# A change to a kernel

A Trainium2 kernel in raw Bass. Each change is traced through the code before it is run; then its result is given, and at the end why.

## The inputs

From the reference program:

~~~python
D_MODEL = 1024
BATCH = 1
SEQ = 512
DEPTH = 2
CHUNK = 64
N_MIXERS = 2
HEAD_SIZE = 64
N_HEADS = D_MODEL // HEAD_SIZE
D_FF = 4 * D_MODEL
CONV_WIDTH = 3
D_DECAY_LORA = 64
D_AAA_LORA = 64
D_MV_LORA = 32
D_GATE_LORA = 160
N_CONV_LAYERS = (DEPTH + 1) // 2
N_RWKV_LAYERS = DEPTH // 2
N_VRES = max(N_RWKV_LAYERS - 1, 0)
N_MOD = 6
NORM_EPS = 1e-6
GN_EPS = 64e-5
DEPTH_2 = 1
N_MEM = 256
RET_HEADS = 4
RET_DV = D_MODEL // 2 // RET_HEADS
RET_DK = RET_DV // 2
RET_QK_W = RET_HEADS * RET_DK
RET_V_W = RET_HEADS * RET_DV
DIFF_HEADS = 4
DIFF_DH = D_MODEL // 2 // DIFF_HEADS // 2
DIFF_DV = 2 * DIFF_DH
DIFF_QK_W = DIFF_HEADS * 2 * DIFF_DH
DIFF_V_W = DIFF_HEADS * DIFF_DV
MIX_W = RET_V_W + DIFF_V_W
IN_COLS = 2 * RET_QK_W + 2 * RET_V_W + 2 * DIFF_QK_W + DIFF_V_W
XATTN_HEADS = 4
XATTN_DH = D_MODEL // XATTN_HEADS
D_FF_2 = ((8 * D_MODEL // 3 + 127) // 128) * 128
RET_CHUNK = 128
Q_BLOCK = 128
ROPE_BASE = 10000.0
EPS = 1e-6
_drawn_inputs = setup_inputs
def setup_inputs(seed=0):
    out = dict(first_inputs(seed))
    for name, value in second_inputs(seed + 1).items():
        if name != "x":
            out[name + "_2"] = value
    return out
def setup_inputs(seed=0):
    import zlib
    import numpy as np
    out = dict(_drawn_inputs(seed))
    spreads = {}
    factors = {'rw_w1': 8.0,
     'rw_w2': 8.0,
     'rw_a0': 6.881,
     'rw_a1': 6.792,
     'rw_a2': 6.791,
     'rw_k_k': 2.892,
     'rw_ln_w': 6.559,
     'rw_ln_b': 8.0,
     'ffn1_norm_2': 6.202,
     'mix_norm_2': 3.218,
     'ret_out_norm_2': 8.0,
     'diff_lq1_2': 4.721,
     'diff_lk1_2': 8.0,
     'diff_out_norm_2': 25.355,
     'xattn_norm_2': 8.0,
     'mem_norm_2': 8.0,
     'ffn2_norm_2': 21.338,
     'final_norm_2': 8.016}
    for name, (base, spread) in spreads.items():
        noise = np.random.default_rng([zlib.crc32(name.encode()), seed]).standard_normal(out[name].shape)
        drawn = base * np.exp(spread * noise) if base else spread * noise
        out[name] = __import__('jax').numpy.asarray(drawn.astype(out[name].dtype))
    for name, factor in factors.items():
        out[name] = (out[name] * factor).astype(out[name].dtype)
    return out
~~~

## The kernel

This version passes the check below. Parts that the changes do not touch are left out, as marked.

~~~python
from contextlib import ExitStack
import math
from concourse import mybir
F32 = mybir.dt.float32
F32R = mybir.dt.float32r
U32 = mybir.dt.uint32
ALU = mybir.AluOpType
ACT = mybir.ActivationFunctionType
AX = mybir.AxisListType.X
MUL, ADD, SUB, MAXO = ALU.mult, ALU.add, ALU.subtract, ALU.max
VECS = ["g00", "g01", "g10", "g11", "final_g", "cw0", "cw1", "cw2",
        "mu0", "mu1", "mu2", "mu3", "mu4", "mu5", "w0", "a0", "k_k", "k_a", "r_k", "ln_w", "ln_b",
        "ffn1_norm", "mix_norm", "xattn_norm", "mem_norm", "ffn2_norm", "final_norm",
# ... lines 14 to 19 stand in the diff
PROJ = [("cw_in", "e", 24, 8), ("cw_out", "m", 8, 8),
        ("mw1_0a", "g", 10, 8), ("mw2_0a", "s", 8, 10), ("mw1_0b", "m", 10, 8), ("mw2_0b", "s", 8, 10),
        ("mw1_0c", "m", 12, 8), ("mw2_0c", "m", 8, 12),
# ... lines 23 to 30 stand in the diff
KIND = {n: k for n, k, _, _ in PROJ}
BLOCKS = {n: nb for n, _, nb, _ in PROJ}
DEPTH_K = {n: kc for n, _, _, kc in PROJ}
WIDE = {"k": 8, "h": 4, "e": 8, "f": 6, "g": 4}
# ... lines 35 to 49 left out
def pieces():
    out = []
    for name, kind, nb, kc in PROJ:
        if kind == "s":
            out += [(name, "s", a, i, kc // 2) for a in range(nb // 2) for i in (END_ORDER if (name, a) == END else range(7))]
            continue
# ... lines 56 to 61 left out
WANT = pieces()
FIRST = {}
LAST = {}
for _u, _p in enumerate(WANT):
    FIRST.setdefault(_p[0], _u)
    LAST[_p[0]] = _u
HALT = FIRST["gw2"]
UNIT = {(_p[0], _p[2], _p[3]): _u for _u, _p in enumerate(WANT) if _p[1] == "s"}
def unit_of(v, i):
    return UNIT[WANT[v][0], WANT[v][2], i]
WHOLE = [u for n in ("da1", "ga1", "da2", "gb1") for u in range(FIRST[n], LAST[n] + 1)]
SPLIT = [u for u in range(len(WANT)) if u not in WHOLE]
SLOT = {u: (i - SPLIT.index(HALT)) % NSPLIT for i, u in enumerate(SPLIT)}
EARLIER = {u: SPLIT[i - NSPLIT] for i, u in enumerate(SPLIT) if i >= NSPLIT and not HALT <= u < HALT + NSPLIT}
POOLED = range(FIRST["w_in"] + 8, LAST["w_in"] + 1)
LOADS = []
RAW = {}
for _u, _p in enumerate(WANT):
    if _p[1] != "s":
        RAW[_u] = len(LOADS)
        LOADS.append((_u, None))
    elif _p[3] == 0:
# ... lines 84 to 95 stand in the diff
        return ("lo", unit_of(v, [0, 1, 4, 5, 6][q]))
    return ("used" if v in WHOLE else "lo", v)
TOKENS = [slice(0, 256), slice(256, 512)]
def steps(name):
    for u in range(FIRST[name], LAST[name] + 1):
        _, kind, a, k0, n = WANT[u]
# ... lines 102 to 117 left out
class Signals:
    def __init__(self, sems):
# ... lines 120 to 122 left out
        self.count = dict.fromkeys(sems, 0)
    def again(self):
        self.counted = True
        self.count = dict.fromkeys(self.sems, 0)
    def up(self, sem, *events, by=1):
        self.count[sem] += by
        for e in events:
            self.value[e] = (self.sems[sem], self.count[sem])
        return self.sems[sem], by
    def at(self, *event):
        return self.value[event] if self.counted else (None, 0)
class Waits:
# ... lines 135 to 137 left out
    def wait_ge(self, sem, value):
        if self.eng is not None and self.passed.get(sem.name, 0) < value:
            self.passed[sem.name] = value
            self.eng.wait_ge(sem, value)
class Counted:
    def then_inc(self, sem, by):
        return self
# ... lines 145 to 155 left out
        self.before = {}
# ... lines 157 to 164 left out
        earlier, self.before[b], self.place[key] = self.before.get(b), key, b
# ... lines 166 to 172 left out
        self.before[b] = self.before[b + 1] = key
# ... lines 174 to 185 left out
    part, at = ("a", j) if j < HALF else ("b", j - HALF)
# ... lines 187 to 194 left out
    at = [[] for _ in range(25)]
# ... lines 196 to 265 left out
def attention_order():
    at = [[] for _ in range(30)]
# ... lines 268 to 282 left out
    for hh in range(4):
        at[5 + 3 * hh].append(("vt", 20 + hh))
        at[DREAD[hh]] += [("dread", hh), ("store", "diff", hh)]
        at[DREAD[hh] + 1].append(("sum", "diff", hh))
# ... lines 287 to 292 left out
    at[13] = [("inverse", "ret")] + at[13] + [("spread", "ret", 0), ("spread", "ret", 1)]
    at[14] += [("spread", "ret", 2), ("spread", "ret", 3)]
    at[17] += [("root", "diff"), ("inverse", "diff")]
    at[18] = [("spread", "diff", hh) for hh in range(3)] + at[18] + [("out", 2)]
    at[19] += [("out", 3), ("out", 4), ("root", "last")]
    at[20] = [("inverse", "last")] + at[20] + [("out", 5), ("out", 6)]
# ... lines 299 to 310 left out
    at = [[] for _ in range(20)]
# ... lines 312 to 323 left out
RESIDUAL = {"cw_out": ("x0", "c", "m0"), "mw2_0a": ("c", "c2", None), "mw2_0b": ("c2", "c3", None), "mw2_0c": ("c3", "r", "r"),
            "w_o": ("back", "m", "m1"), "mw2_1a": ("m", "m2", None), "mw2_1b": ("m2", "m3", None), "mw2_1c": ("m3", "fg", "fg"),
            "f1d_a": ("f1", "f1b", None), "f1d_b": ("f1b", "at", "at"), "w_out": ("at", "xa", "xa"), "wo": ("xa", "f2", "f2"),
            "f2d_a": ("f2", "f2b", None), "f2d_b": ("f2b", "end", "end")}
GATE = {"cw_out": (0, 2), "mw2_0a": (0, 5), "mw2_0b": (0, 5), "mw2_0c": (0, 5), "w_o": (1, 2), "mw2_1a": (1, 5), "mw2_1b": (1, 5), "mw2_1c": (1, 5),
        "f1d_a": 0.5, "f1d_b": 0.5, "w_out": 1.0, "wo": 1.0, "f2d_a": 0.5, "f2d_b": 0.5}
GAINS = {"mw2_1c": "fg1", "f1d_b": "mix_norm", "wo": "ffn2_norm"}
def build(nc, D, out):
    ctx = ExitStack()
# ... lines 333 to 339 stand in the diff
        names += ["w_lo", "w_sum", "w_added1", "w_added2", "v_const", "v_mod", "v_norm", "v_in", "v_evac", "v_mix", "v_scan", "v_attn"]
        names += ["g_mix", "g_scan", "g_ffn", "g_lo"]
        S = Signals({n: ctx.enter_context(nc.semaphore("s_" + n)) for n in names})
        B = Banks()
        ps = ctx.enter_context(nc.psum_tensor("ps", [128, 8, 512], F32))
        X = sb("X", [128, 8, 512])
        GH = sb("GH", [128, 2, 512])
# ... lines 347 to 367 left out
        SQ = (nc.sbuf_base + 31) // 32 * 32
        RG = SQ + 8192
        WK = RG + 40960
        def at_(name, off, shape, dt=F32):
            return nc.alloc_sbuf_tensor_at(name, shape, dt, offset=off)
# ... lines 373 to 379 stand in the diff
        HL = at_("HL", WK + 16384, [128, 8, 512], F32R)
        HID = at_("HID", WK + 32768, [128, 2, 10, 512], F32R)
        HT = at_("HT", WK + 32832, [128, 2, 6, 1792], F32R)
# ... lines 383 to 387 left out
        ada = at_("ada", WK + 107072, [128, NADA, 1024])
# ... lines 389 to 392 left out
        MX = [[at_("M%d%s" % (i, n), WK + 16448 + 32768 * i + 16384 * j, [128, 8, 512], F32R) for j, n in enumerate("HL")]
# ... lines 394 to 403 left out
        nb_ = at_("nb", RG, [128, 9728])
# ... lines 405 to 422 left out
        one = eps6[:, 0:1]
# ... lines 424 to 497 left out
        def piece(v):
            n = 128 * WANT[v][4]
            if WANT[v][1] != "s":
                return loaded(v, RAW[v], n)
# ... lines 502 to 510 stand in the diff
            return fg1 if GAINS[name] == "fg1" else vc(GAINS[name], 0, 8)
        def taken(*key):
            return ps[:, B.place[key]]
        def taken_two(*key):
            return ps[:, B.place[key]:B.place[key] + 2]
        def odd(x, n):
            return x.rearrange("p (n two b) -> p n two b", two=2, b=n)[:, :, 1]
        def pe_program(pe, on):
            def bank(*key, hold=False):
                b, earlier = B.take(key, hold)
                if earlier is not None:
# ... lines 522 to 552 left out
            def dense(name, x, ready, n=512, after=None, mid=None, part=slice(None)):
                o = {}
                for u, mms, ended in list(steps(name))[part]:
                    s = SLOT[u]
                    apart = WANT[u][1] == "k" and not ended
                    on.wait_ge(*S.at("hi", u))
                    for i, (m, k, c) in enumerate(mms):
                        if k == 0:
                            o[m] = bank(name, m, hold=True)[:, 0:n]
                        hi, lo = x(k)
                        w = slice(128 * c, 128 * c + 128)
                        on.wait_ge(*S.at(*high(ready(k))))
                        pe.matmul(o[m], WHs[:, s, w], hi, start=k == 0, stop=False)
                        if apart:
                            continue
                        on.wait_ge(*S.at(*ready(k)))
                        pe.matmul(o[m], WHs[:, s, w], lo, start=False, stop=False)
                        on.wait_ge(*S.at("lo", u))
                        t = pe.matmul(o[m], WLs[:, s, w], hi, start=False, stop=k == DEPTH_K[name] - 1)
                        events = [("full", name, m)] if m in ended and k == DEPTH_K[name] - 1 else []
                        events += [("used", u)] if i == len(mms) - 1 else []
                        if events:
                            t.then_inc(*S.up("mm_dense", *events))
                        if mid:
                            mid(u - FIRST[name], i, len(mms))
                    if apart:
                        on.wait_ge(*S.at("lo", u))
                        for m, k, c in mms:
                            pe.matmul(o[m], WLs[:, s, 128 * c:128 * c + 128], x(k)[0], start=False, stop=False)
                        for i, (m, k, c) in enumerate(mms):
                            on.wait_ge(*S.at(*ready(k)))
                            t = pe.matmul(o[m], WHs[:, s, 128 * c:128 * c + 128], x(k)[1], start=False, stop=False)
                            if i == len(mms) - 1:
                                t.then_inc(*S.up("mm_dense", ("used", u)))
                            if mid:
                                mid(u - FIRST[name], i, len(mms))
                    for m in ended:
                        B.release((name, m))
                    if after:
                        after(u - FIRST[name])
            def fast(name, beside=None):
                src = name.replace("mw2", "mw1")
                HT = inputs(src)
                for a in range(BLOCKS[name] // 2):
# ... lines 597 to 600 left out
                    for i in order:
# ... lines 602 to 606 left out
                        s, n = SLOT[u], WANT[u][4]
# ... lines 608 to 642 left out
            for layer in (0,):
                norm("m0")
                for part in "ab":
                    dense("mw1_0" + part, h, lambda k: ("HL", "m0", k))
                    fast("mw2_0" + part)
                dense("mw1_0c", h, lambda k: ("HL", "m0", k))
                dense("mw2_0c", hm, lambda k: ("mlo", "mw1_0c", k))
# ... lines 650 to 656 stand in the diff
                    on.wait_ge(*S.at("xlo", 24 + k))
                    t = pe.matmul(o, w[:, 128 * k:128 * k + 128], MW["g"][:, k], start=k == 0, stop=k == 7)
                t.then_inc(*S.up("mm_dense", ("full", name, 0), ("used", FIRST[name])))
            dense("wv", xm(0), lambda k: ("xlo", k))
            w, o = raw(FIRST["da1"]), bank("da1", 0)
            for k in range(8):
                for p, x in enumerate("da"):
# ... lines 664 to 667 left out
            w = raw(FIRST["da2"])
            on.wait_ge(*S.at("inner", 0))
            on.wait_ge(*S.at("inner", 1))
            for m in range(8):
                for p, name in enumerate(("dw2", "aw2")):
# ... lines 673 to 695 left out
            dense("wk", xm(0), lambda k: ("xlo", 32 + k), after=keys)
            dense("wr", xm(1), lambda k: ("xlo", 40 + k), after=lambda i: keys(i + 12))
# ... lines 698 to 907 left out
            def norm_within(tag):
                def after(i):
                    if i == 0:
                        total(tag)
                    if i == 2:
                        spread(tag)
# ... lines 914 to 1110 left out
        def act_program(act, on):
# ... lines 1112 to 1144 left out
            def dense(name, evac=None, after=None, part=slice(None)):
                limit = HALT if FIRST[name] < HALT else len(WANT)
                for u, _, ended in list(steps(name))[part]:
                    ahead(u, limit)
                    if after:
                        after(u - FIRST[name])
                    for m in ended:
                        if evac:
                            evac(m)
# ... lines 1154 to 1165 left out
            def norm_within(tag):
                def after(i):
                    if i == 0:
                        root(tag)
                    if i == 2:
                        spread(tag)
# ... lines 1172 to 1176 left out
            def residual(name):
                waiting = []
                def evac(m):
                    _, to, tag = RESIDUAL[name]
                    if not tag:
                        return
                    ready = closed(m)
                    if isinstance(m, tuple):
                        ready, waiting[:] = waiting[:], ready
                        if m == (0, 3):
                            warm(ACT.Sqrt)
                        if m == (BLOCKS[name] // 2 - 1, 6):
                            ready += waiting
                    elif m == 0:
                        warm(ACT.Sqrt)
                    for n, m in ready:
                        on.wait_ge(*S.at("X", to, m))
                        square(tag, n, X[:, m])
                        if name in GAINS:
                            act.activation(HH[:, m], X[:, m], ACT.Identity,
                                           scale=gains(name)[:, m:m + 1]).then_inc(*S.up("a_in", ("HH", tag, m)))
                        if name == "mw2_1c":
                            if n:
                                on.wait_ge(*S.at("acc2", n - 1))
                            act.activation(r1, X[:, m], ACT.Square, scale=vc("final_g", m)).then_inc(*S.up("a_norm", ("sq2", n)))
                return evac
# ... lines 1203 to 1260 left out
            def highs_last(*block):
                def after(i):
                    if i == 0:
                        high_last(*block)
                    if i == 1:
                        high_end(*block)
# ... lines 1267 to 1287 left out
            def mlp(layer):
# ... lines 1289 to 1297 left out
                for part in MLP[layer]:
                    one, two = "mw1_%d%s" % (layer, part), "mw2_%d%s" % (layer, part)
# ... lines 1300 to 1425 left out
            def tokens_first(c, part):
                x = A if part == "at" else K
                on.wait_ge(*S.at("bn", 7))
                for u in range(2):
                    moved(x[:, :, 128 * c + 64 * u:128 * c + 64 * u + 64], by64(taken(part, c, u)), part, c, u,
                          event=("turned", part, c, u))
# ... lines 1432 to 1712 left out
        def dve_program(dve, on):
# ... lines 1714 to 1733 left out
                    dve.tensor_tensor(quarter(v0, 1), quarter(v0, 1), quarter(v0, 0), ADD).then_inc(*S.up("w_sum", ("sum", v)))
# ... lines 1735 to 1737 left out
                    dve.tensor_tensor(quarter(v0, 2), quarter(v0, 2), quarter(v0, 3), ADD).then_inc(*S.up("w_sum", ("sum", v)))
# ... lines 1739 to 1743 left out
                    dve.tensor_tensor(piece(v), piece(v0 + 1), quarter(v, 3), ADD).then_inc(*S.up("w_sum", ("sum", v)))
# ... lines 1745 to 1747 left out
                    dve.tensor_tensor(piece(v), piece(v0 + 2), quarter(v, 4), ADD).then_inc(*S.up("w_sum", ("sum", v)))
            def dense(name, evac=None, after=None, part=slice(None)):
                limit = HALT if FIRST[name] < HALT else len(WANT)
                for u, _, ended in list(steps(name))[part]:
                    ahead(u, limit)
                    if after:
                        after(u - FIRST[name])
                    for m in ended:
                        if evac:
                            evac(m)
# ... lines 1758 to 1760 left out
                dve.tensor_tensor_reduce(tile, tile, cbc, 1.0, 0.0, MUL, ADD, mod[:, u:u + 1]).then_inc(*S.up("v_mod", ("dot", u)))
# ... lines 1762 to 1774 left out
            def norm_within(tag):
                def after(i):
                    if i == 0:
                        inverse(tag)
# ... lines 1779 to 1784 left out
                    dve.tensor_copy(acc[:, 0:n], sqt[0][:, 0:n]).then_inc(*S.up("v_norm", ("acc", tag, f)))
                else:
                    on.wait_ge(*S.at("acc", tag, f - 1))
                    dve.tensor_tensor(acc[:, 0:n], acc[:, 0:n], sqt[f % 2][:, 0:n], ADD).then_inc(*S.up("v_norm", ("acc", tag, f)))
# ... lines 1789 to 1805 left out
            def residual(name):
                waiting = []
                def evac(m):
                    of, to, tag = RESIDUAL[name]
                    if isinstance(m, tuple):
                        draw(name, *m)
                        for n, b in waiting:
                            close(name, n, b)
                        waiting[:] = closed(m)
                        if m == (BLOCKS[name] // 2 - 1, 6):
                            for n, b in waiting:
                                close(name, n, b)
                        return
                    on.wait_ge(*S.at("full", name, m))
                    if of in ("x0", "back"):
                        on.wait_ge(*S.at("X", of, 7))
                    else:
                        on.wait_ge(*S.at("X", of, m))
                    if isinstance(GATE[name], tuple):
                        on.wait_ge(*S.at("mod", 6 * GATE[name][0] + GATE[name][1]))
                    dve.scalar_tensor_tensor(out=X[:, m], in0=taken(name, m), scalar=gate(name, m), in1=X[:, m], op0=MUL,
                                             op1=ADD).then_inc(*S.up("v_evac", ("X", to, m), ("free", name, m)))
                    close(name, m, m)
                return evac
# ... lines 1830 to 1840 left out
                        dve.tensor_copy(acc2, r1).then_inc(*S.up("v_norm", ("acc2", n)))
                    else:
                        on.wait_ge(*S.at("acc2", n - 1))
                        dve.tensor_tensor(acc2, acc2, r1, ADD).then_inc(*S.up("v_norm", ("acc2", n)))
# ... lines 1845 to 1870 left out
                dve.tensor_tensor(H8[:, f], H8[:, f], H8[:, g], ADD).then_inc(*S.up("v_norm", ("acc", "a", g)))
# ... lines 1872 to 1875 left out
                    dve.tensor_tensor(mod[:, u:u + 1], mod[:, u:u + 1], adab[:, u:u + 1], ADD).then_inc(*S.up("v_mod", ("col", u)))
# ... lines 1877 to 1881 left out
            def first(f):
# ... lines 1883 to 1898 left out
            for i in range(2):
                on.wait_ge(*S.at("csig", i))
                dve.tensor_tensor(cbc[:, 512 * i:512 * i + 512], cbc[:, 512 * i:512 * i + 512], sqt[i],
                                  MUL).then_inc(*S.up("v_mod", ("cs", i)))
            on.wait_ge(*S.at("vec"))
            dve.scalar_tensor_tensor(out=oka[:, :], in0=adab[:, 8:16], scalar=1.0, in1=vc("g00", 0, 8), op0=ADD,
                                     op1=MUL).then_inc(*S.up("v_mod", ("gb",)))
# ... lines 1906 to 1910 left out
            def conv(n):
                j, what = n // 3, n % 3
                c, i = j % 4, j % 2
                if what == 0 and j == 0:
                    on.wait_ge(*S.at("full", "cw_in", 0))
                    for u in uu:
                        dve.memset(u[:, 0:2], 0.0).then_inc(*S.up("v_evac", ("upad",)))
                if what == 1:
# ... lines 1919 to 1922 left out
                    dve.tensor_tensor(uu[i][:, 2:514], cg[i], taken("cw_in", n), MUL).then_inc(*S.up("v_evac", ("u", j), ("free", "cw_in", n)))
# ... lines 1924 to 1927 left out
                    dve.tensor_scalar(cv[c], uu[i][:, 0:512], vc("cw0", j), None, MUL).then_inc(*S.up("v_evac", ("z0", j)))
                    on.wait_ge(*S.at("z0", j))
                    dve.scalar_tensor_tensor(out=cv[c], in0=uu[i][:, 1:513], scalar=vc("cw1", j), in1=cv[c], op0=MUL,
                                             op1=ADD).then_inc(*S.up("v_evac", ("z1", j)))
                    on.wait_ge(*S.at("z1", j))
                    dve.scalar_tensor_tensor(out=cv[c], in0=uu[i][:, 2:514], scalar=vc("cw2", j), in1=cv[c], op0=MUL,
                                             op1=ADD).then_inc(*S.up("v_evac", ("z", j)))
                if what == 2:
                    on.wait_ge(*S.at("full", "cw_in", n))
                    on.wait_ge(*S.at("z", j))
                    dve.tensor_tensor(cv[c], cv[c], taken("cw_in", n), MUL).then_inc(*S.up("v_evac", ("zb", j), ("free", "cw_in", n)))
                    on.wait_ge(*S.at("zhi", j))
                    dve.tensor_tensor(HM[:, 1, j], cv[c], HM[:, 0, j].bitcast(F32), SUB).then_inc(*S.up("v_in", ("zlo", j)))
            dense("cw_in", conv, lambda i: first(i + 2) if i < 6 else ada_step())
            dense("cw_out", residual("cw_out"), ada_step)
            def hidden(name):
                def evac(m):
                    x = tmp_[:, m % 4]
                    on.wait_ge(*S.at("mhi", name, m))
                    dve.tensor_tensor(x, x, x, MUL).then_inc(*S.up("v_evac", ("t2", name, m)))
                    on.wait_ge(*S.at("t2", name, m))
                    dve.tensor_tensor(HM[:, 1, m], x, HM[:, 0, m].bitcast(F32), SUB).then_inc(*S.up("v_in", ("mlo", name, m)))
                return evac
            def first_combination(src, k, even, t1):
                dve.tensor_tensor(t1, even[:, early], even[:, late], SUB).then_inc(*S.up("v_in", ("T1", src, k)))
            def combinations(src, k, even, odd, t1, t2, t3, t4):
                dve.tensor_tensor(t3, odd[:, late], even[:, late], SUB).then_inc(*S.up("v_in", ("T3", src, k)))
                on.wait_ge(*S.at("T1", src, k))
                dve.scalar_tensor_tensor(out=t2, in0=t1, scalar=-1.0, in1=odd[:, late], op0=MUL, op1=SUB).then_inc(*S.up("v_in", ("T2", src, k)))
                if k < DEPTH_K[src.replace("mw1", "mw2")] // 2 - 1:
                    fourth_combination(src, k, odd, t2, t4)
            def fourth_combination(src, k, odd, t2, t4):
                on.wait_ge(*S.at("T2", src, k))
                dve.scalar_tensor_tensor(out=t4, in0=t2, scalar=-1.0, in1=odd[:, early], op0=MUL, op1=SUB).then_inc(*S.up("v_in", ("T4", src, k)))
            def low(src, k, g, x):
                on.wait_ge(*S.at("ch", src, k, g))
                HT = inputs(src)
                dve.tensor_tensor(HT[:, 1, k, GROUP[g]], x, HT[:, 0, k, GROUP[g]].bitcast(F32), SUB).then_inc(*S.up("v_in", ("cl", src, k, g)))
            def low_odd(src, k, t12, t34, odd):
                on.wait_ge(*S.at("ch", src, k, 2))
                HT = inputs(src)
                dve.tensor_tensor(HT[:, 1, k, BOTH], t34, HT[:, 0, k, BOTH].bitcast(F32),
                                  SUB).then_inc(*S.up("v_in", ("cl", src, k, 2), ("cl", src, k, 3)))
# ... lines 1971 to 2002 left out
            def last_lows(name):
                m = BLOCKS[name] - 1
                T = staged(name)
                return low_last(name, m // 2, T[:, 0], T[:, 1], tmp_[:, m % 4])
            def mlp(layer, after=None):
# ... lines 2008 to 2015 left out
                def within(i):
# ... lines 2017 to 2020 left out
                    elif after:
                        after(i)
                    if i == 11:
                        on.wait_ge(*S.at("mod", 6 * layer + 5))
                        dve.tensor_scalar(ngate[:, 8 * layer:8 * layer + 8], mod[:, 48 * layer + 40:48 * layer + 48], -1.0, None,
                                          MUL).then_inc(*S.up("v_mod", ("ngate", layer)))
                def before_last(name, step):
                    return (lambda i: step(i) if i < LAST[name] - FIRST[name] else None) if step else None
                for part in MLP[layer]:
# ... lines 2030 to 2036 stand in the diff
            mlp(0, ada_step)
            on.wait_ge(*S.at("full", "norm", "r"))
            dve.memset(H[:, :, 0:1], 0.0).then_inc(*S.up("v_mix", ("pad",)))
            for i in range(6):
                dve.tensor_scalar(omu[:, 8 * i:8 * i + 8], vc("mu%d" % i, 0, 8), -1.0, 1.0, MUL, ADD).then_inc(*S.up("v_mix", ("omu",)))
            dve.tensor_scalar(oka[:, :], vc("k_a", 0, 8), -1.0, 1.0, MUL, ADD).then_inc(*S.up("v_mix", ("oka",)))
            def mix_sum(t):
# ... lines 2044 to 2048 left out
                dve.scalar_tensor_tensor(out=x, in0=H[:, f, 0:512], scalar=vc("mu%d" % mu, f), in1=x, op0=MUL,
                                         op1=ADD).then_inc(*S.up("v_mix", ("mixb" if split else "xlo", t)))
            def mix_low(t):
                i, f = MIXES[t // 8][1], t % 8
                on.wait_ge(*S.at("xhi", t))
                dve.tensor_tensor(MX[i][1][:, f], ML[i][:, f], MX[i][0][:, f].bitcast(F32),
                                  SUB).then_inc(*S.up("v_mix", ("xlo", t)))
# ... lines 2056 to 2071 left out
            def copied(name, key, dst):
                def evac(m):
                    if m % 2 == 0:
                        on.wait_ge(*S.at("full", name, m))
                        dve.tensor_copy(dst[:, m], taken(name, m)).then_inc(*S.up("v_evac", (key, m), ("free", name, m)))
                return evac
            starts = [sum(MIX_V[:i]) for i in range(len(MIX_V) + 1)]
# ... lines 2079 to 2089 left out
            dve.tensor_copy(T64[half(1)], taken("da1", 0)[half(1)]).then_inc(*S.up("v_evac", ("inner", 1), ("free", "da1", 0)))
            dense("ga1", None, lambda i: key_steps("ga1"))
            on.wait_ge(*S.at("used", LAST["da1"]))
            for f in range(8):
                mu = MIXES[5][0]
                dve.tensor_scalar(ML[1][:, f], H[:, f, 1:513], omu[:, 8 * mu + f:8 * mu + f + 1], None,
                                  MUL).then_inc(*S.up("v_mix", ("mixa", 40 + f)))
# ... lines 2097 to 2100 left out
            dve.memset(cmask, 1.0).then_inc(*S.up("v_mix", ("cmask1",)))
            on.wait_ge(*S.at("cmask1"))
            dve.memset(cmask[:, 0:512:64], 0.0).then_inc(*S.up("v_mix", ("cmask",)))
            def keys(i):
                for what, f in KEYS[i]:
                    if what == "mix":
                        mix_low(f)
                    if what == "decay":
# ... lines 2109 to 2111 left out
                        dve.tensor_tensor_scan(lc, cmask, lc, 0.0, MUL, ADD).then_inc(*S.up("v_mix", ("sc", f)))
                        on.wait_ge(*S.at("sc", f))
                        dve.tensor_copy(lmid[:, f, :], lc[:, 31:512:64]).then_inc(*S.up("v_mix", ("lm", f)))
                        if f >= 4:
                            on.wait_ge(*S.at("lm", f))
                            lm = lmid[:, f, :].rearrange("p (c o) -> p c o", o=1).to_broadcast([128, 8, 64])
                            dve.tensor_tensor(c64(lc), c64(lc), lm, SUB).then_inc(*S.up("v_mix", ("lc2", f)))
                    if what == "factor":
                        on.wait_ge(*S.at("lc2", f))
                        dve.tensor_copy(fct[:, f, :], X[:, f, 63:512:64]).then_inc(*S.up("v_mix", ("fc", f)))
                        on.wait_ge(*S.at("kab", f))
                        on.wait_ge(*S.at("a1", f))
                        dve.tensor_tensor(K[:, f], K[:, f], kab, MUL).then_inc(*S.up("v_mix", ("K0", f)))
                    if what == "key":
                        on.wait_ge(*S.at("kk", f))
                        on.wait_ge(*S.at("K0", f))
                        dve.tensor_tensor(K[:, f], K[:, f], taken("wk", f), MUL).then_inc(*S.up("v_mix", ("K2", f), ("free", "wk", f)))
                    if what in ("root", "inverse"):
                        u = ur[:, 32 * f:32 * f + 32]
                        if what == "root":
                            on.wait_ge(*S.at("full", "sums", f))
                            dve.tensor_scalar(u, taken("sums", f)[:, 0:32], 1e-24, None, MAXO).then_inc(*S.up("v_mix", ("mx", f), ("free", "sums", f)))
                        else:
                            on.wait_ge(*S.at("sr", f))
                            dve.reciprocal(u, u).then_inc(*S.up("v_mix", ("ur", f)))
                    if what == "unit":
                        on.wait_ge(*S.at("full", "unit", f))
                        dve.tensor_tensor(H8[:, f], H8[:, f], taken("unit", f), MUL).then_inc(*S.up("v_mix", ("h8", f), ("free", "unit", f)))
                        on.wait_ge(*S.at("h8", f))
                        on.wait_ge(*S.at("l0", f))
                        dve.scalar_tensor_tensor(out=L[:, f], in0=H8[:, f], scalar=-1.0, in1=L[:, f], op0=MUL,
                                                 op1=MUL).then_inc(*S.up("v_mix", ("l", f)))
            def receptance(m):
                on.wait_ge(*S.at("full", "wr", m))
                on.wait_ge(*S.at("e", m))
                dve.tensor_tensor(R[:, m], taken("wr", m), X[:, m], MUL).then_inc(*S.up("v_mix", ("R", m), ("free", "wr", m)))
# ... lines 2148 to 2150 left out
            dve.tensor_tensor(fct[:, :, 0:7], fct[:, :, 0:7], lmid[:, :, 1:8], ADD).then_inc(*S.up("v_mix", ("fct",)))
            def group(c, hf, part):
                g = 2 * c + hf
                T, Pm, XT = units(Tb[c % 3], hf), Pb[c % 2], XTb[c % 2]
                if part in ("pa", "pk"):
# ... lines 2156 to 2158 left out
                    if part == "pa":
                        on.wait_ge(*S.at("R", 7))
                        dve.tensor_tensor(fj(T), near, m1, MUL).then_inc(*S.up("v_scan", ("T0", c, hf)))
                        dve.tensor_tensor(jf(units(Mbrb[c % 3], hf)), far, mR, MUL).then_inc(*S.up("v_scan", ("br", c, hf), ("free", "pa", c, hf)))
                        on.wait_ge(*S.at("T0", c, hf))
                        dve.tensor_tensor(by64(T), by64(T), id2, ADD).then_inc(*S.up("v_scan", ("T", c, hf, -1)))
                    else:
                        dve.tensor_tensor(jf(Makb[g % 4]), near, mA, MUL).then_inc(*S.up("v_scan", ("Mak", c, hf)))
                        dve.tensor_tensor(jf(units(Mkrb[c % 3], hf)), far, mR, MUL).then_inc(*S.up("v_scan", ("Mkr", c, hf), ("free", "pk", c, hf)))
# ... lines 2168 to 2184 left out
                    dve.tensor_tensor(x[:, 0], x[:, 0], o[:, 0], ADD).then_inc(*S.up("v_scan", ("half", c, lv)))
# ... lines 2186 to 2217 left out
                            dve.tensor_tensor(x, x, o, ADD).then_inc(*S.up("v_scan", ("S0", cc, hf), ("free", "state", cc, hf)))
                            on.wait_ge(*S.at("S0", cc, hf))
                            dve.tensor_tensor(by64(x), by64(x), fb, MUL).then_inc(*S.up("v_scan", ("S", cc, hf)))
                        else:
                            dve.tensor_tensor(by64(x), by64(o), fb, MUL).then_inc(*S.up("v_scan", ("S", cc, hf), ("free", "state", cc, hf)))
# ... lines 2223 to 2227 left out
                    dve.tensor_tensor(x, x, w, MUL).then_inc(*S.up("v_scan", ("gw", c)))
# ... lines 2229 to 2241 left out
                        dve.tensor_tensor(x[:, fs], x[:, fs], gn[:, fs], MUL).then_inc(*S.up("v_scan", ("gx", c, f), *free))
                        on.wait_ge(*S.at("gx", c, f))
                        dve.tensor_tensor(x[:, fs], x[:, fs], V[:, fs, 128 * c:128 * c + 128], ADD).then_inc(*S.up("v_scan", ("o", c, f)))
# ... lines 2245 to 2250 left out
                        dve.tensor_tensor(GHs[:, 1, j], GH[:, j], GHs[:, 0, j].bitcast(F32), SUB).then_inc(*S.up("v_scan", ("ghlo", j)))
# ... lines 2252 to 2276 left out
                    dve.tensor_tensor(YT[:, n], YT[:, n], K[:, n], MUL).then_inc(*S.up("v_evac", ("og", n)))
                if n:
                    on.wait_ge(*S.at("oghi", n - 1))
                    dve.tensor_tensor(MX[0][1][:, n - 1], YT[:, n - 1], MX[0][0][:, n - 1].bitcast(F32), SUB).then_inc(*S.up("v_in", ("oglo", n - 1)))
# ... lines 2281 to 2290 left out
                    dve.tensor_tensor(rb, ra, ra, MUL).then_inc(*S.up("v_norm", ("rr",)))
# ... lines 2292 to 2297 left out
                    dve.tensor_tensor(rb, rb, ra, MUL).then_inc(*S.up("v_norm", ("rec", "fg2")))
# ... lines 2299 to 2313 left out
                        dve.tensor_tensor(pr[i], pr[i], sqt[j % 2], MUL).then_inc(*S.up("v_evac", ("h3", n, j)))
# ... lines 2315 to 2317 left out
                        dve.tensor_tensor(pr[i], taken(*up), pr[i - 1], MUL).then_inc(*S.up("v_evac", ("h3", n, j), ("free", *up)))
                    if not quick:
                        on.wait_ge(*S.at("hhi", n, j))
                        dve.tensor_tensor(HID[:, 1, at], pr[i], HID[:, 0, at].bitcast(F32), SUB).then_inc(*S.up("v_in", ("hlo", n, j)))
# ... lines 2322 to 2347 left out
                    dve.tensor_tensor(pr[2 * (j % 3) + e], taken(name, m), rstd, MUL).then_inc(*S.up("v_evac", ("pr", n, j, e), ("free", name, m)))
# ... lines 2349 to 2366 left out
            def attend(what, *x):
# ... lines 2368 to 2373 left out
                    dve.tensor_tensor(P(k), P(k), rot[:, 0], MUL).then_inc(*S.up("v_attn", ("rb", k)))
                    on.wait_ge(*S.at("rb", k))
                    dve.tensor_tensor(P(k), P(k), sqt[k % 2], ADD).then_inc(*S.up("v_attn", ("rotated", k)))
                if what == "lam":
                    on.wait_ge(*S.at("att"))
                    dve.tensor_tensor_reduce(lqj[:, 0:64], lq[:, 0:64], lq[:, 64:128], 1.0, 0.0, MUL, ADD, st[:, 0:1]).then_inc(*S.up("v_attn"))
# ... lines 2380 to 2382 left out
                    dve.tensor_tensor(st[:, 4:5], st[:, 3:4], st[:, 2:3], SUB).then_inc(*S.up("v_attn", ("lam3",)))
                    on.wait_ge(*S.at("lam3"))
                    dve.tensor_scalar(st[:, 4:5], st[:, 4:5], -LAMBDA_INIT, None, ADD).then_inc(*S.up("v_attn", ("lam",)))
# ... lines 2386 to 2405 left out
                        dve.tensor_scalar(sc[:, 1:2], sc[:, 0:1], -0.125, None, MUL).then_inc(*S.up("v_attn", ("nm", n, cc)))
# ... lines 2407 to 2418 left out
                    dve.tensor_tensor(s1[:, 3:4], s1[:, 3:4], st[:, 4:5], MUL).then_inc(*S.up("v_attn", ("d1", n)))
# ... lines 2420 to 2441 left out
                if what == "out":
# ... lines 2443 to 2446 left out
                    dve.scalar_tensor_tensor(out=HL[:, j], in0=so(kind, hh), scalar=1.0 if kind == "ret" else 1.0 - LAMBDA_INIT,
                                             in1=HH[:, j].bitcast(F32), op0=MUL, op1=SUB).then_inc(*S.up("v_attn", ("olo", j)))
                if what == "msq":
                    add_square("mem", x[0], 256)
                if what == "msum":
                    on.wait_ge(*S.at("root", "mem"))
                    dve.reciprocal(r4[:, 0:2], r4[:, 0:2]).then_inc(*S.up("v_norm", ("rec", "mem")))
                if what == "mt":
# ... lines 2455 to 2457 left out
                    dve.scalar_tensor_tensor(out=MEM[:, f], in0=MEM[:, f], scalar=vc("mem_norm", f), in1=taken("rb", "mem")[:, 0:256],
                                             op0=MUL, op1=MUL).then_inc(*S.up("v_norm", *done))
                if what == "ml":
                    f = x[0]
                    on.wait_ge(*S.at("mnhi", f))
                    dve.tensor_tensor(MNs[:, 1, f], MEM[:, f], MNs[:, 0, f].bitcast(F32), SUB).then_inc(*S.up("v_in", ("mnlo", f)))
# ... lines 2464 to 2476 left out
            def norm_beside(i):
                if i == 1:
                    inverse("xa")
                if 6 <= i < 14:
                    f = i - 6
                    on.wait_ge(*S.at("HH", "xa", f))
                    dve.tensor_tensor(HL[:, f], sqt[f % 2], HH[:, f].bitcast(F32), SUB).then_inc(*S.up("v_in", ("HL", "xa", f)))
# ... lines 2484 to 2488 left out
            def key_value(m):
                if m % 2 == 0:
# ... lines 2491 to 2493 left out
                    dve.tensor_copy(o, taken("wkv", m)[:, 0:256]).then_inc(*S.up("v_evac", ("kv", m), ("free", "wkv", m)))
            def recall(what, n):
                sc = stat[:, 4 * (n % 4):4 * (n % 4) + 4]
                if what == "score":
# ... lines 2498 to 2500 left out
                    dve.tensor_reduce(sc[:, 0:1], taken("xs", n)[:, 0:256], AX, MAXO).then_inc(*S.up("v_attn", ("xvm", n)))
                    on.wait_ge(*S.at("xvm", n))
                    dve.tensor_scalar(sc[:, 1:2], sc[:, 0:1], -0.0625, None, MUL).then_inc(*S.up("v_attn", ("xnm", n)))
                if what == "share":
                    on.wait_ge(*S.at("xex", n))
                    dve.reciprocal(sc[:, 3:4], sc[:, 2:3]).then_inc(*S.up("v_attn", ("xrec", n)))
                    on.wait_ge(*S.at("xrec", n))
                    dve.tensor_scalar(EBx[:, n % 4], EBx[:, n % 4], sc[:, 3:4], None, MUL).then_inc(*S.up("v_attn", ("xshared", n)))
                if what == "read":
                    for e in range(2):
                        k = 2 * n + e
                        on.wait_ge(*S.at("oxhi", k))
                        dve.tensor_tensor(OX[1][:, k], taken("xo", n, e), OX[0][:, k].bitcast(F32),
                                          SUB).then_inc(*S.up("v_attn", ("oxlo", k), ("free", "xo", n, e)))
# ... lines 2515 to 2523 left out
            def draw_end(i, bank, m, hf, sign, *events):
# ... lines 2525 to 2527 left out
                dve.scalar_tensor_tensor(out=x, in0=taken(*END, bank)[:, 0:256], scalar=sign * GATE["f2d_b"], in1=x, op0=MUL,
                                         op1=ADD).then_inc(*S.up("v_evac", ("drawn", *END, i), *events))
            def reciprocal_end(hf):
                cs = slice(2 * hf, 2 * hf + 2)
                on.wait_ge(*S.at("root", "end", hf))
                dve.reciprocal(r4[:, cs], r4[:, cs]).then_inc(*S.up("v_norm", ("rec", "end", hf)))
            def outs(hf, fs):
# ... lines 2535 to 2538 left out
                for f in fs:
                    dve.scalar_tensor_tensor(out=OUT[:, f, ts], in0=X[:, f, ts], scalar=vc("final_norm", f), in1=taken("rb", "end", hf)[:, 0:256],
                                             op0=MUL, op1=MUL).then_inc(*S.up("v_norm", ("out", f, hf)))
# ... lines 2542 to 2569 left out
        def pool_program(pool, on):
            for o, i in ((ident, "ident"), (bones, "bones"), (cen, "cen"), (negm, "negm"), (msk, "msk")):
                pool.dma_start(o[:, :], D[i]).then_inc(*S.up("table_in", ("tables",), by=16))
            def added(name, pairs):
                for a in pairs:
                    v = FIRST[name] + 7 * a
                    for i, q, part in ((1, 1, 0), (4, 2, 2)):
                        on.wait_ge(*S.at("raw", v, q))
                        pool.dma_start(quarter(v, q), D[name][a, part], accum_op=ADD).then_inc(*S.up("w_added%d" % q, ("sum", unit_of(v, i)), by=16))
            for u in range(16, 96):
                on.wait_ge(*(S.at("dot", u - NADA) if u >= 16 + NADA else S.at("ada", 7)))
                pool.dma_start(ada[:, u % NADA], D["adaw"][u]).then_inc(*S.up("ada_in%d" % (u % NADA), ("ada", u), by=16))
            for f in range(8):
                on.wait_ge(*S.at("X", "r", f))
            pool.dma_start(D["x_keep"], X[:, :, :]).then_inc(*S.up("x_kept", ("kept",), by=16))
# ... lines 2585 to 2598 left out
            def ffn(n):
                for j in range(22):
# ... lines 2601 to 2604 left out
                    if j == 20 and KIND["f%dd_b" % n] == "s":
                        added("f%dd_b" % n, [0])
                    if j >= 3:
                        on.wait_ge(*S.at("sg", n, j))
# ... lines 2609 to 2615 stand in the diff
                s, n = SLOT[v], 128 * WANT[v][4]
                on.wait_ge(*S.at("hi", v))
                pool.tensor_tensor(WLs[:, s, 0:n], piece(v), WHs[:, s, 0:n].bitcast(F32), SUB).then_inc(*S.up("g_lo", ("lo", v)))
            for hh in range(4):
# ... lines 2620 to 2622 left out
        def sp_program(sp, on):
            def weights(first, last):
                for r in range(first, last):
                    v, q = LOADS[r]
                    name, kind, a, k, n = WANT[v]
# ... lines 2628 to 2637 stand in the diff
            sp.dma_start(cbc, D["cb"]).then_inc(*S.up("c_in", ("cb",), by=16))
            sp.dma_start(adab[:, :], D["adab"]).then_inc(*S.up("const_in", by=16))
            sp.dma_start(vec[:, :], D["vec"]).then_inc(*S.up("const_in", ("vec",), by=16))
            for f in range(8):
                for u in (8 + f, f):
                    sp.dma_start(ada1[:, u], D["adaw"][u]).then_inc(*S.up("ada_first%d" % u, ("ada", u), by=16))
                if f < NRAW:
                    weights(f, f + 1)
            weights(NRAW, HALT_LOAD)
            for hf in range(2):
                on.wait_ge(*S.at("T", 3, hf, 4))
            weights(HALT_LOAD, HALT_LOAD + NRAW)
            on.wait_ge(*S.at("Y", 3, 1))
            sp.dma_start(X[:, :, :], D["x_keep"]).then_inc(*S.up("x_in", ("X", "back", 7), by=16))
            a, m = RAW[FIRST["w_in"]] + AHEAD + NRAW, RAW[FIRST["w_out"]] + AHEAD + NRAW
            weights(HALT_LOAD + NRAW, a)
            on.wait_ge(*S.at("used", LAST["f1d_b"]))
            sp.dma_start(att[:, 0:3200], D["att"]).then_inc(*S.up("const_in", by=16))
            sp.dma_start(lq, D["lq"]).then_inc(*S.up("const_in", ("att",), by=16))
            weights(a, m)
            on.wait_ge(*S.at("vt", 23))
            sp.dma_start(MEM[:, :, :], D["memT"]).then_inc(*S.up("x_in", ("mem",), by=16))
            weights(m, len(LOADS))
            for hf in range(2):
                for f in range(0, 8, 2):
                    on.wait_ge(*S.at("out", f + 1, hf))
                    sp.dma_start(out[:, f:f + 2, TOKENS[hf]], OUT[:, f:f + 2, TOKENS[hf]]).then_inc(*S.up("out_done", ("stored",), by=16))
            on.wait_ge(*S.at("stored"))
            sp.nop()
        for counting in (True, False):
            if counting:
# ... lines 2669 to 2672 left out
                continue
# ... lines 2674 to 2679 left out
def kernel(**inp):
# ... lines 2681 to 2728 left out
        at = 0
# ... lines 2730 to 2787 left out
    arrays, D = {}, {}
    for n, v in d.items():
        v = np.ascontiguousarray(v)
        arrays["in_" + n] = v
        D[n] = nc.dram_tensor("in_" + n, v.shape, mb.dt.from_np(v.dtype), kind="ExternalInput").ap()
    D["x_keep"] = nc.dram_tensor("x_keep", (128, 8, 512), mb.dt.float32, kind="Internal").ap()
# ... lines 2794 to 2798 left out
~~~

## The check

Each version is built for the chip and then run in the instruction-level simulator with its race detector on. The run must end, and the outputs must be finite and agree with the reference within bounds. A version can fail by a data race, a semaphore race, a deadlock, NaN or inf, wrong values, a read of memory that it has not written, or a refusal by the build. The simulator fills memory that was never written with NaN and refuses most reads of bytes that still belong to an earlier tile.

## Change 1, to the kernel above

~~~diff
--- before.py
+++ after.py
@@ -14,6 +14,7 @@
         "ret_norm", "diff_norm"]
 VOFF = {n: 8 * i for i, n in enumerate(VECS)}
 NRAW = 4
+NLOAD = 8
 NSPLIT = 3
 NADA = 3
 AHEAD = 2
@@ -23,8 +24,8 @@
         ("wv", "g", 8, 8), ("da1", "m", 1, 8), ("ga1", "m", 1, 8), ("da2", "k", 8, 1), ("gb1", "m", 1, 8),
         ("wk", "g", 8, 8), ("wr", "g", 8, 8),
         ("gw2", "k", 8, 2), ("w_o", "g", 8, 8),
-        ("mw1_1a", "g", 12, 8), ("mw2_1a", "s", 8, 12), ("mw1_1b", "m", 12, 8), ("mw2_1b", "s", 8, 12),
-        ("mw1_1c", "m", 8, 8), ("mw2_1c", "m", 8, 8),
+        ("mw1_1a", "g", 12, 8), ("mw2_1a", "s", 8, 12), ("mw1_1b", "m", 10, 8), ("mw2_1b", "s", 8, 10),
+        ("mw1_1c", "m", 10, 8), ("mw2_1c", "s", 8, 10),
         ("f1gu_a", "f", 24, 8), ("f1d_a", "s", 8, 12), ("f1gu_b", "m", 20, 8), ("f1d_b", "s", 8, 10),
         ("w_in", "f", 24, 8), ("w_out", "g", 8, 8), ("wkv", "m", 16, 8), ("wq", "m", 8, 8), ("wo", "g", 8, 8),
         ("f2gu_a", "f", 24, 8), ("f2d_a", "s", 8, 12), ("f2gu_b", "m", 20, 8), ("f2d_b", "s", 8, 10)]
@@ -84,12 +85,32 @@
         for _q in range(5):
             RAW[_u, _q] = len(LOADS)
             LOADS.append((_u, _q))
-PLACE = []
-for _u, _q in LOADS:
-    PLACE.append(NRAW if _q == 1 else (len(PLACE) - PLACE.count(NRAW)) % NRAW)
-EARLIER_LOAD = {r: max((i for i in range(r) if PLACE[i] == PLACE[r]), default=None) for r in range(len(LOADS))}
+RING = 4096
+HALT_LOAD = RAW[HALT]
+START = []
+IN_RING = []
+_at = 0
+for _r, (_u, _q) in enumerate(LOADS):
+    if _q == 1:
+        START.append(None)
+        continue
+    _n = 128 * WANT[_u][4]
+    if _r == HALT_LOAD or _at + _n > RING:
+        _at = 0
+    START.append(_at)
+    IN_RING.append(_r)
+    _at += _n
+LOADED = {r: i % NLOAD for i, r in enumerate(IN_RING)}
+def columns(r):
+    return range(START[r], START[r] + 128 * WANT[LOADS[r][0]][4])
+def overwritten(r):
+    if START[r] is None:
+        return [i for i in range(r) if START[i] is None][-1:]
+    first = HALT_LOAD if r >= HALT_LOAD else 0
+    new = columns(r)
+    return [i for i in range(max(first, r - 12), r)
+            if START[i] is not None and columns(i)[0] <= new[-1] and new[0] <= columns(i)[-1]]
 QUARTER = [0, 1, 1, 2, 3]
-HALT_LOAD = RAW[HALT]
 def load_read(load):
     v, q = LOADS[load]
     if q is not None:
@@ -333,7 +354,7 @@
     with ctx:
         def sb(name, shape, dt=F32):
             return ctx.enter_context(nc.sbuf_tensor(name, shape, dt))
-        names = [f"w_raw{i}" for i in range(NRAW + 1)] + [f"ada_in{i}" for i in range(NADA)] + [f"ada_first{i}" for i in range(16)]
+        names = [f"w_raw{i}" for i in range(NLOAD)] + ["w_raw_sum"] + [f"ada_in{i}" for i in range(NADA)] + [f"ada_first{i}" for i in range(16)]
         names += [f"x_first{i}" for i in range(4)] + ["x_in", "c_in", "const_in", "table_in", "x_kept", "out_done"]
         names += ["mm_dense", "mm_norm", "mm_mixer", "mm_scan", "mm_attn"]
         names += ["w_hi", "a_warm", "a_norm", "a_in", "a_evac", "a_mix", "a_scan", "a_attn"]
@@ -373,7 +394,7 @@
         sqa = at_("sqa", SQ, [128, 4, 512])
         sqt = [sqa[:, 0], sqa[:, 1]]
         acc, rstd = sqa[:, 2], sqa[:, 3]
-        raw_ = at_("raw", RG, [128, NRAW, 1024])
+        raw_ = at_("raw", RG, [128, RING])
         WHs = at_("WHs", RG + 16384, [128, NSPLIT, 1024], F32R)
         WLs = at_("WLs", RG + 16384 + 4096 * NSPLIT, [128, NSPLIT, 1024], F32R)
         HH = at_("HH", WK, [128, 8, 512], F32R)
@@ -502,9 +523,9 @@
             i = WANT[v][3]
             return wsum2[:, 0:n] if i == 2 else quarter(v, [0, 1, None, 4, 2, 3, 4][i])
         def loaded(v, r, n):
-            if PLACE[r] == NRAW:
+            if START[r] is None:
                 return (wsum0 if v < HALT else wsum)[:, 0:n]
-            return raw_[:, PLACE[r], 0:n]
+            return raw_[:, START[r]:START[r] + n]
         def quarter(v, q):
             return loaded(v, RAW[unit_of(v, 0), q], 128 * WANT[v][4])
         def gains(name):
@@ -650,7 +671,7 @@
             norm("r")
             def raw(u):
                 on.wait_ge(*S.at("raw", u))
-                return raw_[:, PLACE[RAW[u]]]
+                return raw_[:, START[RAW[u]]:START[RAW[u]] + 1024]
             def gates(name):
                 w, o = raw(FIRST[name]), bank(name, 0)
                 for k in range(8):
@@ -2030,7 +2051,7 @@
                     one, two = "mw1_%d%s" % (layer, part), "mw2_%d%s" % (layer, part)
                     if KIND[two] == "s":
                         dense(one, hidden_fast(one), before_last(one, within if part == "a" else after))
-                        dense(two, last_lows(one)(residual(two)), (lambda i: after(i) if i in (3, 10, 17, 24, 26) else None) if after else None)
+                        dense(two, last_lows(one)(residual(two)), (lambda i: after(i) if i in (10, 12, 17, 19, 24) else None) if after else None)
                     else:
                         dense(one, hidden(one), within if part == "a" else after)
                         dense(two, residual(two), after)
@@ -2609,7 +2630,7 @@
                         pool.tensor_tensor(pr[2 * (j % 3)], sqt[j % 2], rstd, MUL).then_inc(*S.up("g_ffn", ("gr", n, j)))
                 if KIND["f%dd_b" % n] == "s":
                     added("f%dd_b" % n, [1, 2, 3])
-            for part in "ab":
+            for part in "abc":
                 added("mw2_1" + part, [0, 1, 2, 3])
             ffn(1)
             for v in POOLED:
@@ -2628,10 +2649,10 @@
                     if KIND[name] in "efg":
                         name, a = (name + "_m", a - WIDE[KIND[name]]) if kind == "m" else (name + "_k", a)
                     src = D[name][a, :, 128 * k:128 * (k + n)] if kind == "m" else D[name][a, k if q is None else QUARTER[q]]
-                    if EARLIER_LOAD[r] is not None and not HALT_LOAD <= r < HALT_LOAD + NRAW:
-                        on.wait_ge(*S.at(*load_read(EARLIER_LOAD[r])))
+                    for i in overwritten(r):
+                        on.wait_ge(*S.at(*load_read(i)))
                     event = ("raw", v) if q is None else ("raw", v, q)
-                    sp.dma_start(loaded(v, r, 128 * n), src).then_inc(*S.up("w_raw%d" % PLACE[r], event, by=16))
+                    sp.dma_start(loaded(v, r, 128 * n), src).then_inc(*S.up("w_raw_sum" if q == 1 else "w_raw%d" % LOADED[r], event, by=16))
             for i in range(4):
                 b = slice(2 * i, 2 * i + 2)
                 sp.dma_start(X[:, b, :], D["xT"][:, b, :]).then_inc(*S.up("x_first%d" % i, ("X", "x0", 2 * i + 1), by=16))
~~~

### Trace

1. Diff, in order.
 - `NLOAD = 8`: the number of load semaphores.
 - `PROJ`: mw1_1b/mw2_1b go from 12 to 10 blocks, mw1_1c/mw2_1c from 8 to 10, and mw2_1c becomes kind "s".
 - `PLACE` and `EARLIER_LOAD` give way to a ring of 4096 columns: `START`, `LOADED`, `overwritten`. `HALT_LOAD` moves up.
 - Semaphores: `w_raw0..7` and `w_raw_sum`.
 - `raw_` becomes `[128, RING]`; `loaded` and `raw` slice by `START`.
 - DVE: the steps at which `after` runs in the fast MLP change.
 - Pool: `added` also runs for mw2_1c.
 - SP: waits on every load in `overwritten(r)`; the new semaphore names.

2. Widths and space. 12+10+10 = 32 blocks, the same 4096 hidden columns as 12+12+8. `raw_` was 4·1024 floats and is now 4096, the same 16384 bytes before `WHs` at RG+16384. A load is placed only if `_at + _n <= RING`, so it stays inside. `raw(u)` reads 1024 columns. On the assumption that pieces are 8 blocks wide in `da1`, `ga1`, `da2` and `gb1`, it reads exactly what was loaded. How PE, ACT and the packing handle a mw2_1c of kind "s" is in left-out lines, so nothing is concluded there.

3. `after` steps. (3,10,17,24,26) becomes (10,12,17,19,24): five calls either way, all below 28 units, so the count of `ada_step` is unchanged.

4. Can a load semaphore be shared by two loads in flight? Loads i-8 and i share `w_raw`. The narrowest piece deducible from the printed widths is 4 blocks, 512 columns ("g" pieces, `WIDE["g"] = 4`). Nine disjoint loads would need 4608 columns, more than 4096, so among loads i-8..i some pair overlaps and the later one has waited for a reader of the earlier, or for `("T", 3, hf, 4)` where the pair straddles `HALT_LOAD`. In an "s" section eight ring loads span at most about eleven entries with the `_q == 1` ones, inside `r - 12`. The conversions that SP waits for run in load order, so that reader lies behind load i-8's reader too. For the PE-read pieces: da1 falls at 3072, ga1 at 0, da2 at 1024, gb1 at 2048, each overlapped by wk loads four to seven places on. Within eight, so `w_raw0..7` hold up.

5. HALT. The ring restarts at 0: gw2 at 0 and 1024, w_o at 2048 and 2560 after `("T", 3, hf, 4)`; 3072 and 3584 after `("Y", 3, 1)`. The old code put the fourth load at 3072, so 2560..3072 is now written earlier than before. What the scan keeps in those columns is in left-out lines, so it stays undecided.

6. Could SP block for ever? Following the ring, f1d_b ends at 640, so w_in loads 0..5 start at 640, 1408, 2176, 2944, 0, 768. The last one issued before `S.at("used", LAST["f1d_b"])` is number 5, which overlaps w_in 0 and 1 and waits for their lo. The old slot rule also waited for number 1. At w_out, loads 0..5 sit at 1024..4096 and wait only for w_in pieces. Inside an "s" group of 768 columns, four loads with one wrap never overlap each other. No cycle appears.

7. Do the accumulating DMAs still stand alone on their semaphores? The lines are
 `on.wait_ge(*S.at("raw", v, q))`
 `pool.dma_start(quarter(v, q), D[name][a, part], accum_op=ADD).then_inc(*S.up("w_added%d" % q, ("sum", unit_of(v, i)), by=16))`.
 All groups share `w_added1` for q=1 and `w_added2` for q=2. Nothing in the loop waits for a previous accumulate; the only brake is the load of the next group.
 For q=1, `overwritten` returns the previous `None` load, and `load_read` gives lo of unit 1, which comes after sum 1 of the previous group. `w_added1` is still serialised.

8. For q=2, the old rule gave four slotted loads per group, so q2 of group g+1 took the slot of q2 of group g and waited for lo of its unit 4, whose operand is that sum. In the new ring, mw2_1a starts at 2048 (gw2 to 2048, w_o 8·512+4·1024 back to 2048, mw1_1a 8·512+8·1024 back to 2048). With 768 columns:
 - group 0: q0 2048, q2 2816, q3 0, q4 768.
 - group 1: q0 1536, q2 2304, q3 3072, q4 0.
 - group 2: q0 768, q2 1536, q3 2304, q4 3072.
 - group 3: q0 0, q2 768, q3 1536, q4 2304.
 Group 1's q2 (2304..3072) overlaps group 0's q2 (2816..3584): ordered. Group 2's q2 (1536..2304) overlaps only group 1's q0 in the latest lap, so SP waits for lo of unit 0. Before it, q0 waited for group 0's q4 and q1 for group 1's unit 1. None of these lies behind group 1's unit 4.

9. Does another path close it? Unit 1's lo precedes unit 4's conversion in order, and a split slot looks only three units back. Pool itself passes straight from group 1's q2 accumulate to the waits for group 2's raw q1 and q2. So group 2's accumulate can be issued while group 1's is in flight, both raising `w_added2`. Group 1's wait is for 16·2 = 32 and group 2's for 48, counting mw2_1a as the first user. The Trainium skill, on DMA semaphores, says a shared count with two DMAs in flight can pass early, because the later one's engine completions fill it; it also says DMAs are not ordered by sharing a queue. So different increments can meet the wait for 32. Nothing printed closes this.

10. Other groups. Group 3's q2 at 768 overlaps group 2's q0 only, so the fault repeats there. The new `added("mw2_1c", ...)` goes through the same loop. The reader's data hazard (the accumulate perhaps not landed) is the consequence of that wait, not a separate fault.

11. Weighing. The ring's own load semaphores and the printed deadlock paths close. The fault that stands is the lost serialisation of `w_added2`, which the old fixed slots gave as a side effect. It is structural, first met in mw2_1a. Undecided hidden places (the scan's columns 2560..3072, mw2_1c on PE) remain secondary. The forecast is a semaphore race.

Verdict before the run: it fails with a semaphore race (chance of passing: 14 in 100).

### Result

The version failed with a semaphore race.

~~~text
SemaphoreRace: Pool (I-26856) increments semaphore 154:s_w_added2 from 32 to 48 and is not ordered after Activation (I-19119)'s wait for it >= 32, which can be met by Pool (I-26852) (incremented it to 32) and also by this update: on hardware the wait may pass after either.
~~~

## Trying a fix

Step 9 found it: Activation's I-19119 waits for `s_w_added2` >= 32, met by Pool's I-26852, while I-26856 raises it to 48; likely mw2_1a's groups 1 and 2. Group 2's accumulate must follow group 1's. `added` serves every name, so the wait belongs there.

~~~diff
--- before.py
+++ after.py
@@ -2592,4 +2592,5 @@
             for o, i in ((ident, "ident"), (bones, "bones"), (cen, "cen"), (negm, "negm"), (msk, "msk")):
                 pool.dma_start(o[:, :], D[i]).then_inc(*S.up("table_in", ("tables",), by=16))
+            sums = {}
             def added(name, pairs):
                 for a in pairs:
@@ -2597,4 +2598,7 @@
                     for i, q, part in ((1, 1, 0), (4, 2, 2)):
                         on.wait_ge(*S.at("raw", v, q))
+                        if q in sums:
+                            on.wait_ge(*S.at("sum", sums[q]))
+                        sums[q] = unit_of(v, i)
                         pool.dma_start(quarter(v, q), D[name][a, part], accum_op=ADD).then_inc(*S.up("w_added%d" % q, ("sum", unit_of(v, i)), by=16))
             for u in range(16, 96):
~~~

Pool now waits for the previous full count on the same `w_added` semaphore, so each increment is ordered after those that an earlier wait counted, across names too. The awaited DMA is already issued and needs nothing from Pool, so no cycle appears; `sums` starts empty in both passes. The remaining risk is a second fault in left-out lines: the scan's columns 2560..3072, or mw2_1c as kind "s". Chance of passing: 80 in 100.

The patched version passed the check.

The run confirms the ordering; the patched version was not run on a chip. The wait cures the fault. Group 2's q=2 accumulate gives up its overlap with group 1's; the q=1 half repeats an order that step 7 already found, and no run tested it alone. "likely mw2_1a's groups 1 and 2" guessed that left-out lines raise nothing earlier. "needs nothing from Pool" is too strong: GPSIMD cores write its descriptors; it needs no later Pool instruction.

## Why change 1 failed

An increment that a `>=` wait did not count is safe when ordered after that wait or after the increments that it counted. The old slots supplied the order through SP's wait for lo of unit 4.

A chip could be harmed. The deciding rule is on the Trainium skill's page "DMA: Bandwidth & Descriptors": two DMAs in flight on one semaphore can satisfy a wait before the earlier has landed, so unit 4 could be converted without its full sum (not run).

The trace in hindsight. Steps 8 and 9 decided it: the recounted starts agree, on the cutting of gw2, w_o and mw1_1a that step 8 takes and that stands in left-out lines, as do the wait for 32 and the rise to 48 that the message prints. Step 4's "da1 falls at 3072" depends on how mw2_0c is cut, which is not printed; step 5's "The old code put the fourth load at 3072" does not, since the old slots count loads modulo four and eight blocks cut alike give a multiple of four. Step 5's doubt over columns 2560..3072 and step 2's over mw2_1c on PE and ACT are settled for the simulator, since the patched version leaves both as they are. Step 10's repeat in group 3 is in the same loop, and the patched version's wait orders it too.

To carry over. When a change alters which buffer a load reuses, list for each DMA completion semaphore which buffer reuse kept its increments apart, and recompute from the new offsets whether the next increment still follows the previous wait or the increments which that wait counted.
